# A change to a kernel

A Trainium2 kernel in Tile. Each change is traced through the code before it is run; then its result is given, and at the end why.

## The inputs

From the reference program:

~~~python
D_MODEL = 2048
BATCH = 1
SEQ = 256
DEPTH = 2
DEC_BATCH = 8
DEC_SEQ = 1
PAST_LEN = 2048
PAGE_SIZE = 128
N_MIXERS = 2
N_A = (DEPTH + N_MIXERS - 1) // N_MIXERS
N_B = DEPTH // N_MIXERS
HEAD_SIZE = 64
N_HEADS = D_MODEL // HEAD_SIZE
D_DECAY_LORA = max(32, int(round(1.8 * D_MODEL ** 0.5 / 32) * 32))
D_AAA_LORA = max(32, int(round(2.5 * D_MODEL ** 0.5 / 32) * 32))
D_GATE_LORA = max(32, int(round(0.6 * D_MODEL ** 0.8 / 32) * 32))
LNX_EPS = 64e-5
D_RNN = D_MODEL
LRU_BLOCKS = 8
LRU_BW = D_RNN // LRU_BLOCKS
LRU_CONV = 4
LRU_C = 8.0
D_FF = 11 * D_MODEL // 4
FFN_CONV = 3
NORM_EPS = 1e-6
N_MOD = 6
kernel_name = "hybrid_rwkv7_rglru_convffn_step"
~~~

The reference program's inputs, by name, type and shape:

~~~text
x_prompt: float32 [1, 256, 2048]
x_sample: float32 [8, 1, 2048]
c_prompt: float32 [1, 2048]
c_sample: float32 [8, 2048]
state_rwkv_wkv: float32 [1, 8, 32, 64, 64]
state_rwkv_shift: float32 [1, 8, 2048]
state_lru_h: float32 [1, 8, 2048]
state_lru_conv: float32 [1, 8, 3, 2048]
state_ffn_conv: float32 [2, 8, 2, 5632]
w_mod: float32 [2, 2048, 12288]
b_mod: float32 [2, 12288]
norm_g: float32 [2, 4, 2048]
rw_mix: float32 [1, 6, 2048]
rw_wr: float32 [1, 2048, 2048]
rw_wk: float32 [1, 2048, 2048]
rw_wv: float32 [1, 2048, 2048]
rw_wo: float32 [1, 2048, 2048]
rw_w0: float32 [1, 2048]
rw_w1: float32 [1, 2048, 96]
rw_w2: float32 [1, 96, 2048]
rw_a0: float32 [1, 2048]
rw_a1: float32 [1, 2048, 128]
rw_a2: float32 [1, 128, 2048]
rw_g1: float32 [1, 2048, 256]
rw_g2: float32 [1, 256, 2048]
rw_kk: float32 [1, 2048]
rw_ka: float32 [1, 2048]
rw_rk: float32 [1, 32, 64]
rw_lnx_g: float32 [1, 2048]
rw_lnx_b: float32 [1, 2048]
lru_w_in: float32 [1, 2048, 4096]
lru_b_in: float32 [1, 4096]
lru_conv_w: float32 [1, 4, 2048]
lru_conv_b: float32 [1, 2048]
lru_wa: float32 [1, 8, 256, 256]
lru_ba: float32 [1, 2048]
lru_wx: float32 [1, 8, 256, 256]
lru_bx: float32 [1, 2048]
lru_lambda: float32 [1, 2048]
lru_w_out: float32 [1, 2048, 2048]
ffn_w_gate: float32 [2, 2048, 5632]
ffn_w_up: float32 [2, 2048, 5632]
ffn_w_down: float32 [2, 5632, 2048]
ffn_conv_w: float32 [2, 3, 5632]
ffn_conv_b: float32 [2, 5632]
~~~

## The kernel

This version passes the check below. Parts that the changes do not touch are left out, as marked.

~~~python
import math
import numpy as np
import concourse.bass as bass
import concourse.tile as tile
from concourse import mybir
F32 = mybir.dt.float32
F32R = mybir.dt.float32r
AF = mybir.ActivationFunctionType
ALU = mybir.AluOpType
PSUM = bass.MemoryType.PSUM
DRAM = bass.MemoryType.DRAM
D = 2048
NCH = 16
TP = 256
NS = 8
T = TP + NS
DFF = 5632
NFF = 44
SEGS = [(0, 12), (12, 24), (24, 34), (34, 44)]
DECAY = math.exp(-0.5)
PAR = {}
def _par_layout():
    off = 0
    for name, n in (("bmod", 192), ("ng", 128), ("mix", 96), ("w0", 16), ("a0", 16), ("kk", 16),
                    ("ka", 16), ("rk", 16), ("lng", 16), ("lnb", 16), ("bin", 32), ("lcw", 64),
                    ("lcb", 16), ("lba", 16), ("lbx", 16), ("lam", 16), ("fcw", 264), ("fcb", 88)):
        PAR[name] = off
        off += n
    return off
NPAR = _par_layout()
CST = {}
# ... lines 32 to 36 left out
    def add(name, a):
        CST[name] = (sum(x.shape[1] for x in parts), a.shape[1])
        parts.append(a.astype(np.float32))
# ... lines 40 to 44 left out
    win = np.zeros((128, 134))
# ... lines 46 to 49 left out
    for jj in range(4):
# ... lines 51 to 62 left out
CONSTS = _consts()
NCST = CONSTS.shape[1]
def _main_pieces(W, mt_groups, k0, k1):
    out = []
    for g in mt_groups:
        cols = []
        for (w, m) in g:
            cols.append(W[w][k0 * 128:k1 * 128, m * 128:(m + 1) * 128])
        a = np.concatenate(cols, 1).reshape((k1 - k0) // 2, 2, 128, 512)
        out.append(a.transpose(0, 2, 1, 3).reshape(-1, 128, 1024))
    return out
def prepare(inp):
    A = {k: np.asarray(v) for k, v in inp.items()}
    f = np.float32
    X = {}
    def chm(a):
        return a.reshape(a.shape[0], -1, 128).transpose(2, 1, 0)
# ... lines 80 to 87 left out
    st = []
    w1 = np.concatenate([A["rw_w1"][0], np.zeros((D, 32), f)], 1)
    lw = np.concatenate([w1, A["rw_a1"][0], A["rw_g1"][0]], 1)
    st.append(lw.reshape(8, 2, 128, 512).transpose(0, 2, 1, 3).reshape(8, 128, 1024))
    g4 = [[(0, 4 * g + m) for m in range(4)] for g in range(4)]
    for nm in ("rw_wk", "rw_wv", "rw_wr", "rw_wo"):
        st += _main_pieces([A[nm][0]], g4, 0, 16)
    def ffn(i):
        r = []
        W = [A["ffn_w_gate"][i], A["ffn_w_up"][i]]
        for (a, b) in SEGS:
            r += _main_pieces(W, [[(0, m), (0, m + 1), (1, m), (1, m + 1)] for m in range(a, b, 2)], 0, 16)
            r += _main_pieces([A["ffn_w_down"][i]], g4, a, b)
        return r
# ... lines 102 to 113 left out
    st = np.concatenate(st, 0)
    X["wst"] = st.reshape(n // 2, 2, 128, 1024).transpose(0, 2, 1, 3).reshape(n // 2, 128, 2048)
    w2 = np.concatenate([A["rw_w2"][0], np.zeros((32, D), f)], 0)
    lu = np.stack([w2, A["rw_a2"][0], A["rw_g2"][0][:128], A["rw_g2"][0][128:]], 0)
# ... lines 118 to 120 left out
    def pr(a):
        cols.append(a.reshape(-1, 128).T)
# ... lines 123 to 125 left out
    for nm in ("rw_w0", "rw_a0", "rw_kk", "rw_ka", "rw_rk", "rw_lnx_g", "rw_lnx_b", "lru_b_in",
               "lru_conv_w", "lru_conv_b", "lru_ba", "lru_bx", "lru_lambda", "ffn_conv_w", "ffn_conv_b"):
# ... lines 128 to 133 left out
    X["slh"] = chm(A["state_lru_h"][0])
    X["slc"] = A["state_lru_conv"][0].reshape(8, 3, 16, 128).transpose(3, 1, 2, 0)
    X["sfc"] = A["state_ffn_conv"].reshape(2, 8, 2, 44, 128).transpose(0, 4, 2, 3, 1)
    X["swkv"] = A["state_rwkv_wkv"][0].reshape(8, 16, 2, 4, 16, 64).transpose(2, 3, 1, 0, 4, 5).reshape(8, 128, 1024)
    return {k: np.ascontiguousarray(v, dtype=f) for k, v in X.items()}
OUTS = dict(yT=(128, 16, T), shT=(128, 16, 9), pS=(16, 2, 64, 64), sS=(8, 128, 1024), lhT=(128, 16, 9),
            lcT=(128, 16, 11), lcS=(128, 2, 16, 8), fcT=(2, 128, 44, 10), fcS=(2, 128, 44, 8))
def finish(R):
    y = R["yT"].transpose(2, 1, 0).reshape(T, D)
    sh = R["shT"].transpose(2, 1, 0).reshape(9, D)
    lh = R["lhT"].transpose(2, 1, 0).reshape(9, D)
    lc = R["lcT"].transpose(2, 1, 0).reshape(11, D)
    lcs = R["lcS"].transpose(3, 1, 2, 0).reshape(8, 2, D)
    fc = R["fcT"].transpose(0, 3, 2, 1).reshape(2, 10, DFF)
    fcs = R["fcS"].transpose(0, 3, 2, 1).reshape(2, 8, DFF)
    pw = R["pS"].transpose(0, 1, 3, 2).reshape(1, 1, 32, 64, 64)
    sw = R["sS"].reshape(2, 4, 16, 8, 16, 64).transpose(3, 2, 0, 1, 4, 5).reshape(1, 8, 32, 64, 64)
    s_lc = np.concatenate([lcs, lc[3:, None]], 1)[None]
    s_fc = np.stack([fcs, fc[:, 2:]], 2)
    C = np.ascontiguousarray
    return (C(y[None, :TP]), C(y[TP:, None]), C(pw), C(sh[None, :1]), C(lh[None, :1]), C(lc[None, None, :3]),
            C(fc[:, None, :2]), C(sw), C(sh[None, 1:]), C(lh[None, 1:]), C(s_lc), C(s_fc))
class Pool_:
    def __init__(self, tc, **kw):
        self.cm = tc.tile_pool(**kw)
        self.p = self.cm.__enter__()
    def close(self):
        self.cm.__exit__(None, None, None)
    def __call__(self, shape, dt=F32, tag=None, bufs=None):
        return self.p.tile(shape, dt, name=tag, bufs=bufs)
def build(nc, tc, I, O, dbg=None):
    V, S, G, PE, SP = nc.vector, nc.scalar, nc.gpsimd, nc.tensor, nc.sync
    mult, add, sub = ALU.mult, ALU.add, ALU.subtract
# ... lines 167 to 169 left out
    drp = Pool_(tc, name="drp", bufs=1, space=DRAM)
    res = Pool_(tc, name="res", bufs=1, side="right")
    def bank():
        return psp([128, 512], F32, "bk", 7)
    cT = base([128, 16, 32], F32, "cT")
# ... lines 175 to 178 left out
    def cst(name):
        o, n = CST[name]
        return I["cst"][:, o:o + n]
    U0 = res([128, 16, T + 1], F32, "U0")
    U1 = res([128, 16, T], F32, "U1")
    G.dma_start(U0[:, :, 1:], I["xT"])
    G.dma_start(par, I["par"])
    G.dma_start(onesd, cst("onesd"))
    V.memset(epsn, 1e-6)
    V.memset(U0[:, :, 0:1], 0.0)
    def pv(name, i, n=1):
        o = PAR[name] + i
        return par[:, o:o + n]
# ... lines 192 to 194 left out
    def wm_mm(ps, raw, k0, nk, cols):
        for kk in range(nk):
            for g in range(4):
                PE.matmul(ps[32 * g:32 * g + 32, :cols], cs[:, k0 + kk, :],
                          raw[:, (kk * 4 + g) * cols:(kk * 4 + g + 1) * cols],
                          start=(k0 + kk == 0), stop=(k0 + kk == 15), skip_group_check=True)
    def mod_fin(tt, kind, layer, vec, gi, ch0, n, dst):
        b = pv("bmod", layer * 96 + vec * 16 + ch0, n)[:, :, None].to_broadcast([128, n, 9])
        V.tensor_tensor(dst, tt[:, :, :9], b, op=add)
        if kind == "sh":
            return
        g = pv("ng", (layer * 4 + gi) * 16 + ch0, n)[:, :, None].to_broadcast([128, n, 9])
        if kind == "sc":
            V.scalar_tensor_tensor(dst, dst, 1.0, g, op0=add, op1=mult)
        else:
            V.tensor_tensor(dst, dst, g, op=mult)
    wm_state = dict(i=0, ps=None)
    KIND = ["sh", "sc", "gt", "sh", "sc", "gt"]
    NGI = [None, 0, 1, None, 2, 3]
    def wm_pump(n):
        for _ in range(n):
            i = wm_state["i"]
            if i >= 160:
                return
            wm_state["i"] = i + 1
            v, k = divmod(i, 16)
            raw = wmp([128, 2048], F32, "wmraw", 2)
            SP.dma_start(raw, I["wmr"][i])
            if k == 0:
                wm_state["ps"] = psp([128, 512], F32, "wm", 1)
            wm_mm(wm_state["ps"], raw, k, 1, 512)
            if k == 15:
                layer, vec = (0, v + 2) if v < 4 else (1, v - 4)
                tt = wmp([128, 16, 32], F32, "wmtt", 1)
                V.transpose(tt.rearrange("p a b -> p (a b)"), wm_state["ps"])
                dst = base([128, 16, 9], F32, f"mod{layer}{vec}")
                modt[layer, vec] = dst
                mod_fin(tt, KIND[vec], layer, vec, NGI[vec], 0, 16, dst)
    NPC = I["wst"].shape[0] * 2
    stg = {}
    class Stream:
        def __init__(s):
            s.i = 0
            s.nl = 0
            s.ns = 0
            s.raws = {}
            s.sp = {}
            s.limit = 0
            s.rawset = set(range(8))
        def load_to(s, r):
            while s.nl <= r and 2 * s.nl < s.limit:
                t = stg["p"]([128, 2, 1024], F32, "raw", 3)
                SP.dma_start(t.rearrange("p a b -> p (a b)"), I["wst"][s.nl])
                s.raws[s.nl] = t
                s.nl += 1
# ... lines 250 to 263 left out
        def next(s):
            s.load_to(s.i // 2 + 2)
            s.split_to(s.i + 2)
            r = s.sp.pop(s.i)
            s.i += 1
            return r
    ws = Stream()
    def mm_piece(pss, pc, xh, xl, first, last):
        (h, l), kk = pc
        for m, ps in enumerate(pss):
            sl = slice(m * 128, m * 128 + 128)
            PE.matmul(ps[:, :T], h[:, kk, sl], xh, start=first, stop=False)
            PE.matmul(ps[:, :T], h[:, kk, sl], xl, start=False, stop=False)
            PE.matmul(ps[:, :T], l[:, kk, sl], xh, start=False, stop=last)
    def mm_group(nk, rhs):
        pss = [bank() for _ in range(4)]
        for q in range(nk // 2):
            pc = ws.next()
            for kk in range(2):
                k = 2 * q + kk
                xh, xl = rhs(k)
                mm_piece(pss, (pc, kk), xh, xl, k == 0, k == nk - 1)
        return pss
    def rstd_of(pool, src_list, tag):
        ps = bank()
        for i, s in enumerate(src_list):
            PE.matmul(ps[:, :T], onesd, s, start=(i == 0), stop=(i == len(src_list) - 1))
        sd = pool([128, T], F32, "sd", 1)
        S.activation(sd, ps[:, :T], AF.Sqrt, bias=epsn)
        rs = pool([128, T], F32, tag, 1)
        V.reciprocal(rs, sd)
        return rs
    def split(pool, src, dt_h, dt_l):
        S.copy(dt_h, src)
        V.tensor_sub(dt_l, src, dt_h.bitcast(F32))
    class NormPipe:
        def __init__(s, pool):
            s.pool = pool
            s.ps = bank()
            s.n = 0
        def push(s, ap):
            sq = s.pool([128, T], F32, "sq", 3)
            S.activation(sq, ap, AF.Square)
            PE.matmul(s.ps[:, :T], onesd, sq, start=(s.n == 0), stop=(s.n == 15))
            s.n += 1
        def rstd(s, tag):
            sd = s.pool([128, T], F32, "sd", 1)
            S.activation(sd, s.ps[:, :T], AF.Sqrt, bias=epsn)
            rs = s.pool([128, T], F32, tag, 1)
            V.reciprocal(rs, sd)
            return rs
    class SqAcc:
        def __init__(s, pool):
            s.pool = pool
            s.acc = pool([128, T], F32, "sqacc", 1)
            s.n = 0
        def push(s, ap):
            if s.n == 0:
                S.activation(s.acc, ap, AF.Square)
            else:
                sq = s.pool([128, T], F32, "sq", 3)
                S.activation(sq, ap, AF.Square)
                G.tensor_tensor(s.acc, s.acc, sq, op=add)
            s.n += 1
    def residual_and_h(pool, acc, gt, sc, sh, AH, AL, final=False):
# ... lines 329 to 350 left out
        for j in range(16):
# ... lines 352 to 354 left out
            split(pool, t, AH[:, j, :TP], AL[:, j, :TP])
    stg_pool = Pool_(tc, name="stg", bufs=1)
    stg["p"] = stg_pool
    vres = Pool_(tc, name="vres", bufs=1, side="right")
    U2 = vres([128, 16, T], F32, "U2")
    lw = vres([128, 4, T], F32, "lw")
    rn = vres([128, 4, T], F32, "rn")
    a1p = Pool_(tc, name="a1p", bufs=1, side="right")
    win = a1p([128, 134], F32, "win")
    G.dma_start(win, cst("win"))
# ... lines 365 to 374 left out
    def xx_of(j):
        t = a1p([128, T], F32, "xx", 3)
        G.tensor_tensor(t[:, :TP], U0[:, j, 0:TP], U0[:, j, 1:TP + 1], op=sub)
        G.tensor_tensor(t[:, TP:], st8[:, j], U0[:, j, TP + 1:], op=sub)
        return t
    def mix_of(j, m, xx):
        t = a1p([128, T], F32, "mx", 4)
        V.scalar_tensor_tensor(t, xx, pv("mix", m * 16 + j), U0[:, j, 1:], op0=mult, op1=add)
        return t
# ... lines 384 to 398 left out
        for jj in range(4):
# ... lines 400 to 404 left out
        for jj in range(4):
# ... lines 406 to 415 left out
    for m in (2, 3):
        S.activation(lw[:, m], pl[m][:, :T], AF.Sigmoid)
    def proj(mi, evac):
        ch = {}
        def rhs(k):
            if k not in ch:
                t = mix_of(k, mi, xx_of(k))
                h = a1p([128, T], F32R, "ah", 18)
                l = a1p([128, T], F32R, "al", 18)
                split(a1p, t, h, l)
                ch[k] = (h, l)
            return ch[k]
        for g in range(4):
            pss = mm_group(16, rhs)
            for m in range(4):
                evac(4 * g + m, pss[m])
    nps = {}
    def evac_k(m, ps):
        g, mm = divmod(m, 4)
        S.copy(U1[:, m], ps[:, :T])
        sq = a1p([128, T], F32, "sq", 3)
        S.activation(sq, ps[:, :T], AF.Square, scale=pv("kk", m))
        if mm == 0:
            nps[g] = bank()
        PE.matmul(nps[g][:, :T], win[:, 6 - 2 * mm:134 - 2 * mm], sq, start=(mm == 0), stop=(mm == 3))
        if mm == 3:
            sd = a1p([128, T], F32, "sd", 1)
            S.activation(sd, nps[g][:, :T], AF.Sqrt)
            V.tensor_scalar(sd, sd, 1e-12, None, op0=ALU.max)
            V.reciprocal(rn[:, g], sd)
    proj(2, evac_k)
    proj(3, lambda m, ps: S.copy(U2[:, m], ps[:, :T]))
    proj(0, lambda m, ps: S.copy(U0[:, m, 1:], ps[:, :T]))
    a1p.close()
    stg_pool.close()
    wk = Pool_(tc, name="wk", bufs=1, reuse_waits="tile")
    ident = wk([128, 128], F32, "ident")
    blk = wk([128, 128], F32, "blk")
    cen = wk([128, 128], F32, "cen")
    win = wk([128, 134], F32, "win")
    e4 = wk([128, 4, 128], F32, "e4")
    msi = wk([128, 128], F32, "msi")
    m16 = wk([128, 128], F32, "m16")
    m32 = wk([128, 128], F32, "m32")
    m64 = wk([128, 128], F32, "m64")
    scm = wk([128, 256], F32, "scm")
    for t, nm in ((ident, "ident"), (blk, "blk"), (cen, "cen"), (win, "win"), (msi, "msi"), (m16, "m16"),
                  (m32, "m32"), (m64, "m64"), (scm, "scan")):
        G.dma_start(t, cst(nm))
    G.dma_start(e4.rearrange("p a b -> p (a b)"), cst("e4"))
    hc = wk([128, 1], F32, "hc")
    V.memset(hc, -0.5 * DECAY)
# ... lines 468 to 472 left out
    V.tensor_scalar(omka, pv("ka", 0, 16), -1.0, 1.0, op0=mult, op1=add)
    def zeros(tag, n, cols=512):
        r = []
        for i in range(n):
            t = wk([128, cols // 128, 128], F32, f"{tag}{i}")
            G.memset(t, 0.0)
            r.append(t)
        return r
    bhs, khs, vis, mabs = zeros("bh", 1), zeros("kh", 1), zeros("vi", 1), zeros("mab", 2)
    HH = (slice(0, 64), slice(64, 128))
    def bc4(m):
        return m[:, None, :].to_broadcast([128, 4, 128])
    def bdm():
        return blk.rearrange("p (h x) -> p h x", h=2)
    Pd = {}
    def pair_prep(j):
        g, jj = divmod(j, 4)
        d = Pd[j] = {}
        lu = wk([128, 2, 128], F32, "lu", 2)
# ... lines 492 to 500 left out
        V.tensor_scalar(sg, sg, 0.5, 0.5, op0=mult, op1=add)
        cum = wk([128, TP], F32, "cum", 1)
        V.tensor_tensor_scan(cum, scm, sg, 0.0, op0=mult, op1=add)
        P = d["P"] = wk([128, 4, 65], F32, "P", 3)
        G.memset(P[:, :, 0:1], 1.0)
        c4 = cum.rearrange("p (c t) -> p c t", c=4)
        S.activation(P[:, :, 1:], c4, AF.Exp, scale=-DECAY)
        ip = wk([128, 4, 64], F32, "ip", 1)
        S.activation(ip, c4, AF.Exp, scale=DECAY)
        a = wk([128, TP], F32, "a", 1)
        S.activation(a, psa[:, :TP], AF.Tanh, bias=hw0[:, 16 + j:17 + j], scale=0.5)
        V.tensor_scalar(a, a, 0.5, 0.5, op0=mult, op1=add)
        kk = wk([128, 4, 64], F32, "kk", 1)
        kf = kk.rearrange("p c t -> p (c t)")
        K = U1[:, j, :TP]
        V.scalar_tensor_tensor(kf, K, pv("kk", j), psk[:, :TP], op0=mult, op1=mult)
        b = wk([128, 4, 64], F32, "b", 1)
        G.tensor_tensor(b.rearrange("p c t -> p (c t)"), kf, a, op=mult)
        k2 = wk([128, 4, 64], F32, "k2", 1)
        k2f = k2.rearrange("p c t -> p (c t)")
        V.tensor_scalar(k2f, a, pv("ka", j), omka[:, j:j + 1], op0=mult, op1=add)
        G.tensor_tensor(k2f, k2f, K, op=mult)
        AR = d["AR"] = wk([128, 4, 128], F32, "AR", 3)
        V.scalar_tensor_tensor(AR[:, :, :64], P[:, :, :64], -1.0, kk, op0=mult, op1=mult)
        r4 = U0[:, j, 1:TP + 1].rearrange("p (c t) -> p c t", c=4)
        V.tensor_tensor(AR[:, :, 64:], P[:, :, 1:], r4, op=mult)
        bh, kh, vi = bhs[0], khs[0], vis[0]
        v4 = U2[:, j, :TP].rearrange("p (c t) -> p c t", c=4)
        for h in range(2):
            V.tensor_tensor(bh[HH[h], :, HH[h]], b[HH[h]], ip[HH[h]], op=mult)
            V.tensor_tensor(kh[HH[h], :, HH[h]], k2[HH[h]], ip[HH[h]], op=mult)
            S.copy(vi[HH[h], :, HH[h]], v4[HH[h]])
        rk = wk([128, TP], F32, "sg", 1)
        V.scalar_tensor_tensor(rk, U0[:, j, 1:TP + 1], pv("rk", j), k2f, op0=mult, op1=mult)
        psb = bank()
        PE.matmul(psb[:, :TP], blk, rk, start=True, stop=True)
        bon = d["bon"] = wk([128, TP], F32, "bon", 5)
        V.tensor_tensor(bon, psb[:, :TP], U2[:, j, :TP], op=mult)
        pg = bank()
        for c in range(4):
            PE.matmul(pg[:, c * 128:c * 128 + 128], bh[:, c], AR[:, c], start=True, stop=True)
        pg4 = pg.rearrange("p (c x) -> p c x", c=4)
        mab = d["mab"] = mabs[j % 2]
        for h in range(2):
            V.tensor_tensor(mab[HH[h], :, HH[h]], pg4[HH[h], :, :64],
                            msi[HH[h], None, :64].to_broadcast([64, 4, 64]), op=mult)
        scr = drp([8, 4160], F32, "scr", 3)
        for h in range(2):
            dst = bass.AP(tensor=scr.tensor, offset=scr.offset + h * 4160, ap=[[64, 64], [8320, 4], [1, 64]])
            SP.dma_start(dst, mab[HH[h], :, HH[h]])
        Z = d["Z"] = wk([128, 4, 128], F32, "Z", 2)
        V.tensor_tensor(Z[:, :, :64], pg4[:, :, 64:], msi[:, None, 64:].to_broadcast([128, 4, 64]), op=mult)
        pk = bank()
        for c in range(4):
            PE.matmul(pk[:, c * 128:c * 128 + 128], kh[:, c], AR[:, c], start=True, stop=True)
        KQ = d["KQ"] = wk([128, 4, 192], F32, "KQ", 2)
        V.tensor_tensor(KQ[:, :, :128], pk.rearrange("p (c x) -> p c x", c=4), bc4(msi), op=mult)
        for src, dst in ((bh, Z[:, :, 64:]), (kh, KQ[:, :, 128:])):
            pt = bank()
            for c in range(4):
                PE.transpose(pt[:, c * 128:c * 128 + 128], src[:, c], ident)
            p4 = pt.rearrange("p (c x) -> p c x", c=4)
            for h in range(2):
                S.copy(dst[HH[h]], p4[HH[h], :, HH[h]])
        pt = bank()
        for c in range(4):
            PE.transpose(pt[:, c * 128:c * 128 + 128], vi[:, c], ident)
        Vb = d["Vb"] = wk([128, 4, 128], F32, "Vb", 2)
        S.copy(Vb, pt.rearrange("p (c x) -> p c x", c=4))
        mb = wk([32, 16, 16], F32, "mb", 2)
        src = bass.AP(tensor=scr.tensor, offset=scr.offset, ap=[[1040, 32], [64, 16], [1, 16]])
        SP.dma_start(mb, src)
        xs = wk([32, 2, 16, 16], F32, "xs", 2)
# ... lines 574 to 585 left out
        dst = bass.AP(tensor=sx.tensor, offset=sx.offset, ap=[[256, 32], [8192, 2], [1, 256]])
        SP.dma_start(dst, xs)
        xc = d["xc"] = wk([128, 8, 16], F32, "xc", 2)
        src = bass.AP(tensor=sx.tensor, offset=sx.offset, ap=[[16, 128], [2048, 8], [1, 16]])
        SP.dma_start(xc, src)
    def mm4(lhs, rhs):
        ps = bank()
        for c in range(4):
            PE.matmul(ps[:, c * 128:c * 128 + 128], lhs[:, c], rhs[:, c], start=True, stop=True)
        return ps.rearrange("p (c x) -> p c x", c=4)
    def pair_levels(j):
        d = Pd[j]
        xc, mab, Z = d["xc"], d["mab"], d["Z"]
        X = wk([128, 4, 128], F32, "X", 1)
        XT = wk([128, 4, 128], F32, "XT", 1)
        for x, t in ((0, X), (1, XT)):
            V.tensor_tensor(t.rearrange("p c (b u) -> p c b u", b=8),
                            xc[:, 4 * x:4 * x + 4, None, :].to_broadcast([128, 4, 8, 16]),
                            m16.rearrange("p (b u) -> p b u", b=8)[:, None].to_broadcast([128, 4, 8, 16]), op=mult)
        T1 = wk([128, 4, 128], F32, "T", 1)
        V.tensor_tensor(T1, mm4(mab, X), bc4(m32), op=mult)
        X2 = wk([128, 4, 128], F32, "X2", 1)
        V.tensor_tensor(X2, X, mm4(XT, T1), op=add)
        T2 = wk([128, 4, 128], F32, "T", 1)
        V.tensor_tensor(T2, mm4(mab, X2), bc4(m64), op=mult)
        Fm = wk([128, 4, 128], F32, "X", 1)
        S.copy(Fm, mm4(X2, Z))
        E = d["E"] = wk([128, 4, 128], F32, "E", 2)
        V.tensor_tensor(E, Fm, mm4(T2, Fm), op=add)
    def pair_seq(j):
        d = Pd[j]
        AR, KQ, Vb, E, P = d["AR"], d["KQ"], d["Vb"], d["E"], d["P"]
        Y = d["Y"] = wk([128, TP], F32, "Y", 5)
        St = None
        for c in range(4):
            sq = bank()
            PE.matmul(sq[:, :192], Vb[:, c], KQ[:, c], start=True, stop=False, skip_group_check=True)
            if St is not None:
                PE.matmul(sq[:, :128], St, AR[:, c], start=False, stop=False, skip_group_check=True)
            rt = wk([128, 2, 64], F32, "rt", 2)
            V.tensor_tensor(rt, sq[:, None, :64].to_broadcast([128, 2, 64]), bdm(), op=mult)
            pr = bank()
            PE.transpose(pr[:, :128], rt.rearrange("p a b -> p (a b)"), ident)
            rb = wk([128, 128], F32, "rb", 2)
            S.copy(rb, pr[:, :128])
            PE.matmul(sq[:, 64:192], rb, E[:, c], start=False, stop=True, skip_group_check=True)
            S.copy(Y[:, c * 64:c * 64 + 64], sq[:, 64:128])
            ds = wk([128, 2, 64], F32, "ds", 2)
            V.tensor_tensor(ds, sq[:, None, 128:192].to_broadcast([128, 2, 64]), bdm(), op=mult)
            pd = bank()
            PE.transpose(pd[:, :128], ds.rearrange("p a b -> p (a b)"), ident)
            Sn = wk([128, 128], F32, "St", 3)
            pc = P[:, c, 64:65]
            if St is None:
                V.tensor_scalar(Sn, pd[:, :128], pc, None, op0=mult)
            else:
                V.tensor_tensor(Sn, St, pd[:, :128], op=add)
                V.tensor_scalar(Sn, Sn, pc, None, op0=mult)
            St = Sn
        for h in range(2):
            G.dma_start(O["pS"][j, h], St[HH[h], HH[h]])
    def gn_group(g):
        dl = []
        var = bank()
        for jj in range(4):
            d = Pd[4 * g + jj]
            ps = bank()
            PE.matmul(ps[:, :TP], cen, d["Y"], start=True, stop=True)
            dd = wk([128, TP], F32, "dd", 4)
            S.copy(dd, ps[:, :TP])
            sq = wk([128, TP], F32, "gsq", 1)
            S.activation(sq, ps[:, :TP], AF.Square)
            PE.matmul(var[:, :TP], win[:, 6 - 2 * jj:134 - 2 * jj], sq, start=(jj == 0), stop=(jj == 3))
            dl.append(dd)
        sd = wk([128, TP], F32, "gsd", 1)
        S.activation(sd, var[:, :TP], AF.Sqrt, bias=epsl, scale=1.0 / 64)
        V.reciprocal(sd, sd)
        for jj in range(4):
            j = 4 * g + jj
            d = Pd.pop(j)
            ps = bank()
            PE.matmul(ps[:, :TP], e4[:, jj], sd, start=True, stop=True)
            dd = dl[jj]
            V.tensor_tensor(dd, dd, ps[:, :TP], op=mult)
            V.tensor_scalar(dd, dd, pv("lng", j), pv("lnb", j), op0=mult, op1=add)
            G.tensor_tensor(dd, dd, d["bon"], op=add)
            lu = wk([128, 2, 128], F32, "lu2", 2)
            SP.dma_start(lu.rearrange("p a b -> p (a b)"), I["lup"][j][:, 256:])
            pg = bank()
            for m in range(2):
                PE.matmul(pg[:, :TP], lu[:, m], lw[:, 2 + m, :TP], start=(m == 0), stop=(m == 1))
            V.tensor_tensor(U0[:, j, 1:TP + 1], dd, pg[:, :TP], op=mult)
    sm = {}
    def sample_prep():
        prow = wk([128, 7, 128], F32, "prow")
        G.dma_start(prow, bass.AP(tensor=I["prow"].tensor, offset=I["prow"].offset,
                                  ap=[[7 * 128, 16], [0, 8], [1, 7 * 128]]))
        l8 = wk([128, 4, 32], F32, "l8")
        V.memset(l8, 0.0)
        V.tensor_copy(l8[:, :, :8], lw[:, :, TP:])
        low = []
        for m in range(3):
            ps = bank()
            kk = [(m, 0)] if m < 2 else [(2, 0), (3, 1)]
            for (q, i) in kk:
                raw = wmp([128, 2048], F32, "wmraw", 2)
                SP.dma_start(raw, I["lups"][q])
                for c in range(4):
                    PE.matmul(ps[32 * c:32 * c + 32, :], l8[:, q], raw[:, c * 512:c * 512 + 512],
                              start=(i == 0), stop=(q in (0, 1, 3)), skip_group_check=True)
            t = wk([128, 1024], F32, "smt", 2)[:, :512]
            V.tensor_copy(t, ps)
            dt = drp([8, D], F32, f"sd{m}")
            for c in range(4):
                SP.dma_start(dt[:, c * 512:c * 512 + 512], t[32 * c:32 * c + 8])
            o = wk([128, 128], F32, f"so{m}")
            SP.dma_start(o, bass.AP(tensor=dt.tensor, offset=dt.offset, ap=[[128, 16], [D, 8], [1, 128]]))
            low.append(o)
        tr = []
        for n, src in (("r", U0[:, :, TP + 1:]), ("k", U1[:, :, TP:]), ("v", U2[:, :, TP:])):
            c = wk([128, 16, 8], F32, "c8", 1)
            G.tensor_copy(c, src)
            ps = bank()
            PE.transpose(ps[:, :128], c.rearrange("p a b -> p (a b)"), ident)
            t = wk([128, 128], F32, "s" + n)
            V.tensor_copy(t, ps[:, :128])
            tr.append(t)
        r, k, v = tr
        w, a, g = low
        V.tensor_tensor(w, w, prow[:, 0], op=add)
        S.activation(w, w, AF.Tanh, scale=0.5)
        S.activation(w, w, AF.Exp, bias=hc, scale=-0.5 * DECAY)
        V.tensor_tensor(a, a, prow[:, 1], op=add)
        S.activation(a, a, AF.Tanh, scale=0.5)
        V.tensor_scalar(a, a, 0.5, 0.5, op0=mult, op1=add)
        kk = wk([128, 128], F32, "skk")
        b = wk([128, 128], F32, "sb")
        V.tensor_tensor(kk, k, prow[:, 2], op=mult)
        V.tensor_tensor(b, kk, kk, op=mult)
        n2 = wk([128, 2], F32, "sn2", 2)
        V.tensor_reduce(n2, b.rearrange("p (h x) -> p h x", h=2), axis=mybir.AxisListType.X, op=add)
        S.activation(n2, n2, AF.Sqrt)
        V.tensor_scalar(n2, n2, 1e-12, None, op0=ALU.max)
        V.reciprocal(n2, n2)
        k3 = kk.rearrange("p (h x) -> p h x", h=2)
        V.tensor_tensor(k3, k3, n2[:, :, None].to_broadcast([128, 2, 64]), op=mult)
        V.tensor_tensor(b, kk, a, op=mult)
        V.scalar_tensor_tensor(a, a, -1.0, prow[:, 3], op0=add, op1=mult)
        V.scalar_tensor_tensor(k, a, 1.0, k, op0=add, op1=mult)
        y = wk([128, 128], F32, "sy")
        sm.update(r=r, k=k, v=v, d=w, g=g, kk=kk, b=b, y=y, prow=prow, a=a)
    def sample_piece(i):
        h, vq = divmod(i, 4)
        sl = slice(64 * h, 64 * h + 64)
        vs = slice(64 * h + 16 * vq, 64 * h + 16 * vq + 16)
        def row(t):
            return t[:, None, sl].to_broadcast([128, 16, 64])
        def col(t):
            return t[:, :, None].to_broadcast([128, 16, 64])
        st = wk([128, 16, 64], F32, "ss", 2)
        SP.dma_start(st.rearrange("p a b -> p (a b)"), I["swkv"][i])
        m = wk([128, 1024], F32, "smt", 2).rearrange("p (a b) -> p a b", a=16)
        sa = wk([128, 16], F32, "ssa", 2)
        V.tensor_tensor(m, st, row(sm["kk"]), op=mult)
        V.tensor_reduce(sa, m, axis=mybir.AxisListType.X, op=add)
        G.tensor_tensor(st, st, row(sm["d"]), op=mult)
        V.tensor_tensor(m, row(sm["b"]), col(sa), op=mult)
        V.tensor_tensor(st, st, m, op=sub)
        m = wk([128, 1024], F32, "smt", 2).rearrange("p (a b) -> p a b", a=16)
        G.tensor_tensor(m, row(sm["k"]), col(sm["v"][:, vs]), op=mult)
        V.tensor_tensor(st, st, m, op=add)
        SP.dma_start(O["sS"][i], st.rearrange("p a b -> p (a b)"))
        V.tensor_tensor(m, st, row(sm["r"]), op=mult)
        V.tensor_reduce(sm["y"][:, vs], m, axis=mybir.AxisListType.X, op=add)
    def sample_end():
        y, r, k, v, g, prow = sm["y"], sm["r"], sm["k"], sm["v"], sm["g"], sm["prow"]
        y3 = y.rearrange("p (h x) -> p h x", h=2)
        mu = wk([128, 2], F32, "sn2", 2)
        V.tensor_reduce(mu, y3, axis=mybir.AxisListType.X, op=add)
        V.tensor_scalar(mu, mu, 1.0 / 64, None, op0=mult)
        V.tensor_tensor(y3, y3, mu[:, :, None].to_broadcast([128, 2, 64]), op=sub)
        q = wk([128, 128], F32, "skk2")
        q3 = q.rearrange("p (h x) -> p h x", h=2)
        V.tensor_tensor(q, y, y, op=mult)
        V.tensor_reduce(mu, q3, axis=mybir.AxisListType.X, op=add)
        S.activation(mu, mu, AF.Sqrt, bias=epsl, scale=1.0 / 64)
        V.reciprocal(mu, mu)
        V.tensor_tensor(y3, y3, mu[:, :, None].to_broadcast([128, 2, 64]), op=mult)
        V.tensor_tensor(y, y, prow[:, 5], op=mult)
        V.tensor_tensor(y, y, prow[:, 6], op=add)
        V.tensor_tensor(q, r, k, op=mult)
        V.tensor_tensor(q, q, prow[:, 4], op=mult)
        b2 = wk([128, 2], F32, "sn2", 2)
        V.tensor_reduce(b2, q3, axis=mybir.AxisListType.X, op=add)
        V.tensor_tensor(q3, v.rearrange("p (h x) -> p h x", h=2), b2[:, :, None].to_broadcast([128, 2, 64]), op=mult)
        V.tensor_tensor(y, y, q, op=add)
        V.tensor_tensor(y, y, g, op=mult)
        ps = bank()
        PE.transpose(ps[:, :128], y, ident)
        V.tensor_copy(U0[:, :, TP + 1:], ps[:, :128].rearrange("p (j b) -> p j b", j=16))
    for it in range(17):
        if it < 16:
            pair_prep(it)
        if it >= 1:
            pair_levels(it - 1)
            pair_seq(it - 1)
            if it % 4 == 0:
                gn_group(it // 4 - 1)
        if it == 0:
            sample_prep()
        if 2 <= it < 10:
            sample_piece(it - 2)
        if it == 11:
            sample_end()
        wm_pump(6)
    wk.close()
    vres.close()
    stg_pool = Pool_(tc, name="stg2", bufs=1, reuse_waits="tile")
    stg["p"] = stg_pool
    ws.limit = NPC
    a2p = Pool_(tc, name="a2p", bufs=1, side="right", reuse_waits="tile")
    ch = {}
    def rhs_o(k):
        if k not in ch:
            h = a2p([128, T], F32R, "ah", 16)
            l = a2p([128, T], F32R, "al", 16)
            split(a2p, U0[:, k, 1:], h, l)
            ch[k] = (h, l)
        return ch[k]
    def out_proj(pool, rhs):
        acc = SqAcc(pool)
        for g in range(4):
            pss = mm_group(16, rhs)
            for m in range(4):
                S.copy(U1[:, 4 * g + m], pss[m][:, :T])
                acc.push(pss[m][:, :T])
        return acc
# ... lines 823 to 830 left out
    def ffn(layer, pool, AH, AL, pump):
# ... lines 832 to 834 left out
        ss = pool([128, 44, 8], F32, "fss")
# ... lines 836 to 838 left out
        G.tensor_tensor(ss, ss, t8, op=add)
# ... lines 840 to 879 left out
        return acc
    fp = Pool_(tc, name="fp0", bufs=1, side="right", reuse_waits="tile")
    AH = fp([128, 16, T], F32R, "AH")
    AL = fp([128, 16, T], F32R, "AL")
# ... lines 884 to 887 left out
    fp.close()
    lp = Pool_(tc, name="lp", bufs=1, side="right", reuse_waits="tile")
    AH = lp([128, 16, T], F32R, "AH")
    AL = lp([128, 16, T], F32R, "AL")
# ... lines 892 to 898 left out
    S.activation(e1, e1, AF.Exp, scale=-1.0)
    V.tensor_scalar(e2, e1, 2.0, None, op0=add)
    V.reciprocal(e2, e2)
    V.tensor_tensor(e1, e1, e2, op=mult)
    V.tensor_tensor(e2, e1, e1, op=mult)
    V.memset(e3, 1.0 / 17)
    for n in range(15, 0, -2):
        V.tensor_tensor(e3, e3, e2, op=mult)
        V.tensor_scalar(e3, e3, 1.0 / n, None, op0=add)
    V.tensor_tensor(e3, e3, e1, op=mult)
    V.tensor_scalar(e1, lam, -1.0, 0.0, op0=mult, op1=ALU.max)
    V.scalar_tensor_tensor(sp8, e3, 2.0, e1, op0=mult, op1=add)
    V.tensor_scalar(sp8, sp8, 8.0, None, op0=mult)
# ... lines 912 to 918 left out
    def b8(a):
        return a[:, :, None].to_broadcast([128, 16, 8])
# ... lines 921 to 923 left out
        G.tensor_tensor(ls, ls, l8, op=add)
# ... lines 925 to 994 left out
    lp.close()
    fp = Pool_(tc, name="fp1", bufs=1, side="right", reuse_waits="tile")
    AH = fp([128, 16, T], F32R, "AH")
    AL = fp([128, 16, T], F32R, "AL")
# ... lines 999 to 1001 left out
    for q in range(4):
        SP.dma_start(O["yT"][:, 4 * q:4 * q + 4], U0[:, 4 * q:4 * q + 4, 1:])
    fp.close()
    stg_pool.close()
    res.close()
    drp.close()
    psp.close()
    wmp.close()
    base.close()
def kernel(**inputs):
    import concourse.bacc as bacc
    from concourse.bass_utils import run_bass_kernel_spmd
    X = prepare(inputs)
    nc = bacc.Bacc("TRN2", target_bir_lowering=False, num_devices=1)
    I = {k: nc.dram_tensor("in_" + k, v.shape, F32, kind="ExternalInput").ap() for k, v in X.items()}
    O = {k: nc.dram_tensor("out_" + k, s, F32, kind="ExternalOutput").ap() for k, s in OUTS.items()}
    with tile.TileContext(nc) as tc:
        build(nc, tc, I, O)
    r = run_bass_kernel_spmd(nc, [{"in_" + k: v for k, v in X.items()}], core_ids=[0])
    return finish({k: np.asarray(r.results[0]["out_" + k]) for k in OUTS})
~~~

## The check

Each version is built for the chip and then run in the instruction-level simulator with its race detector on. The run must end, and the outputs must be finite and agree with the reference within bounds. A version can fail by a data race, a semaphore race, a deadlock, NaN or inf, wrong values, a read of memory that it has not written, or a refusal by the build. The simulator fills memory that was never written with NaN and refuses most reads of bytes that still belong to an earlier tile. Tile gives a tile its slot at its first write; tiles of one tag take their slots in the order in which the code first writes them, while other ready work may be reordered; a deadlock over slots is found when the kernel is built.

## Change 1, to the kernel above

~~~diff
--- before.py
+++ after.py
@@ -180,7 +180,6 @@
         o, n = CST[name]
         return I["cst"][:, o:o + n]
     U0 = res([128, 16, T + 1], F32, "U0")
-    U1 = res([128, 16, T], F32, "U1")
     G.dma_start(U0[:, :, 1:], I["xT"])
     G.dma_start(par, I["par"])
     G.dma_start(onesd, cst("onesd"))
@@ -356,7 +355,10 @@
     stg_pool = Pool_(tc, name="stg", bufs=1)
     stg["p"] = stg_pool
     vres = Pool_(tc, name="vres", bufs=1, side="right")
-    U2 = vres([128, 16, T], F32, "U2")
+    K8 = vres([128, 16, 8], F32, "K8")
+    V8 = vres([128, 16, 8], F32, "V8")
+    Kd = drp([16, 128, TP], F32, "Kd")
+    Vd = drp([16, 128, TP], F32, "Vd")
     lw = vres([128, 4, T], F32, "lw")
     rn = vres([128, 4, T], F32, "rn")
     a1p = Pool_(tc, name="a1p", bufs=1, side="right")
@@ -430,9 +432,14 @@
             for m in range(4):
                 evac(4 * g + m, pss[m])
     nps = {}
+    def spill(m, ps, dst, d8):
+        t = a1p([128, T], F32, "sp", 3)
+        S.copy(t, ps[:, :T])
+        G.tensor_copy(d8[:, m], t[:, TP:])
+        SP.dma_start(dst[m], t[:, :TP])
     def evac_k(m, ps):
         g, mm = divmod(m, 4)
-        S.copy(U1[:, m], ps[:, :T])
+        spill(m, ps, Kd, K8)
         sq = a1p([128, T], F32, "sq", 3)
         S.activation(sq, ps[:, :T], AF.Square, scale=pv("kk", m))
         if mm == 0:
@@ -444,7 +451,7 @@
             V.tensor_scalar(sd, sd, 1e-12, None, op0=ALU.max)
             V.reciprocal(rn[:, g], sd)
     proj(2, evac_k)
-    proj(3, lambda m, ps: S.copy(U2[:, m], ps[:, :T]))
+    proj(3, lambda m, ps: spill(m, ps, Vd, V8))
     proj(0, lambda m, ps: S.copy(U0[:, m, 1:], ps[:, :T]))
     a1p.close()
     stg_pool.close()
@@ -452,14 +459,13 @@
     ident = wk([128, 128], F32, "ident")
     blk = wk([128, 128], F32, "blk")
     cen = wk([128, 128], F32, "cen")
-    win = wk([128, 134], F32, "win")
     e4 = wk([128, 4, 128], F32, "e4")
     msi = wk([128, 128], F32, "msi")
     m16 = wk([128, 128], F32, "m16")
     m32 = wk([128, 128], F32, "m32")
     m64 = wk([128, 128], F32, "m64")
     scm = wk([128, 256], F32, "scm")
-    for t, nm in ((ident, "ident"), (blk, "blk"), (cen, "cen"), (win, "win"), (msi, "msi"), (m16, "m16"),
+    for t, nm in ((ident, "ident"), (blk, "blk"), (cen, "cen"), (msi, "msi"), (m16, "m16"),
                   (m32, "m32"), (m64, "m64"), (scm, "scan")):
         G.dma_start(t, cst(nm))
     G.dma_start(e4.rearrange("p a b -> p (a b)"), cst("e4"))
@@ -478,7 +484,7 @@
             G.memset(t, 0.0)
             r.append(t)
         return r
-    bhs, khs, vis, mabs = zeros("bh", 1), zeros("kh", 1), zeros("vi", 1), zeros("mab", 2)
+    bhs, khs, vis, mabs = zeros("bh", 2), zeros("kh", 2), zeros("vi", 2), zeros("mab", 4)
     HH = (slice(0, 64), slice(64, 128))
     def bc4(m):
         return m[:, None, :].to_broadcast([128, 4, 128])
@@ -501,7 +507,7 @@
         V.tensor_scalar(sg, sg, 0.5, 0.5, op0=mult, op1=add)
         cum = wk([128, TP], F32, "cum", 1)
         V.tensor_tensor_scan(cum, scm, sg, 0.0, op0=mult, op1=add)
-        P = d["P"] = wk([128, 4, 65], F32, "P", 3)
+        P = d["P"] = wk([128, 4, 65], F32, "P", 5)
         G.memset(P[:, :, 0:1], 1.0)
         c4 = cum.rearrange("p (c t) -> p c t", c=4)
         S.activation(P[:, :, 1:], c4, AF.Exp, scale=-DECAY)
@@ -512,7 +518,10 @@
         V.tensor_scalar(a, a, 0.5, 0.5, op0=mult, op1=add)
         kk = wk([128, 4, 64], F32, "kk", 1)
         kf = kk.rearrange("p c t -> p (c t)")
-        K = U1[:, j, :TP]
+        K = wk([128, TP], F32, "kj", 2)
+        SP.dma_start(K, Kd[j])
+        vj = wk([128, TP], F32, "vj", 2)
+        SP.dma_start(vj, Vd[j])
         V.scalar_tensor_tensor(kf, K, pv("kk", j), psk[:, :TP], op0=mult, op1=mult)
         b = wk([128, 4, 64], F32, "b", 1)
         G.tensor_tensor(b.rearrange("p c t -> p (c t)"), kf, a, op=mult)
@@ -520,12 +529,12 @@
         k2f = k2.rearrange("p c t -> p (c t)")
         V.tensor_scalar(k2f, a, pv("ka", j), omka[:, j:j + 1], op0=mult, op1=add)
         G.tensor_tensor(k2f, k2f, K, op=mult)
-        AR = d["AR"] = wk([128, 4, 128], F32, "AR", 3)
+        AR = d["AR"] = wk([128, 4, 128], F32, "AR", 5)
         V.scalar_tensor_tensor(AR[:, :, :64], P[:, :, :64], -1.0, kk, op0=mult, op1=mult)
         r4 = U0[:, j, 1:TP + 1].rearrange("p (c t) -> p c t", c=4)
         V.tensor_tensor(AR[:, :, 64:], P[:, :, 1:], r4, op=mult)
-        bh, kh, vi = bhs[0], khs[0], vis[0]
-        v4 = U2[:, j, :TP].rearrange("p (c t) -> p c t", c=4)
+        bh, kh, vi = bhs[j % 2], khs[j % 2], vis[j % 2]
+        v4 = vj.rearrange("p (c t) -> p c t", c=4)
         for h in range(2):
             V.tensor_tensor(bh[HH[h], :, HH[h]], b[HH[h]], ip[HH[h]], op=mult)
             V.tensor_tensor(kh[HH[h], :, HH[h]], k2[HH[h]], ip[HH[h]], op=mult)
@@ -535,12 +544,12 @@
         psb = bank()
         PE.matmul(psb[:, :TP], blk, rk, start=True, stop=True)
         bon = d["bon"] = wk([128, TP], F32, "bon", 5)
-        V.tensor_tensor(bon, psb[:, :TP], U2[:, j, :TP], op=mult)
+        V.tensor_tensor(bon, psb[:, :TP], vj, op=mult)
         pg = bank()
         for c in range(4):
             PE.matmul(pg[:, c * 128:c * 128 + 128], bh[:, c], AR[:, c], start=True, stop=True)
         pg4 = pg.rearrange("p (c x) -> p c x", c=4)
-        mab = d["mab"] = mabs[j % 2]
+        mab = d["mab"] = mabs[j % 4]
         for h in range(2):
             V.tensor_tensor(mab[HH[h], :, HH[h]], pg4[HH[h], :, :64],
                             msi[HH[h], None, :64].to_broadcast([64, 4, 64]), op=mult)
@@ -548,12 +557,12 @@
         for h in range(2):
             dst = bass.AP(tensor=scr.tensor, offset=scr.offset + h * 4160, ap=[[64, 64], [8320, 4], [1, 64]])
             SP.dma_start(dst, mab[HH[h], :, HH[h]])
-        Z = d["Z"] = wk([128, 4, 128], F32, "Z", 2)
+        Z = d["Z"] = wk([128, 4, 128], F32, "Z", 4)
         V.tensor_tensor(Z[:, :, :64], pg4[:, :, 64:], msi[:, None, 64:].to_broadcast([128, 4, 64]), op=mult)
         pk = bank()
         for c in range(4):
             PE.matmul(pk[:, c * 128:c * 128 + 128], kh[:, c], AR[:, c], start=True, stop=True)
-        KQ = d["KQ"] = wk([128, 4, 192], F32, "KQ", 2)
+        KQ = d["KQ"] = wk([128, 4, 192], F32, "KQ", 4)
         V.tensor_tensor(KQ[:, :, :128], pk.rearrange("p (c x) -> p c x", c=4), bc4(msi), op=mult)
         for src, dst in ((bh, Z[:, :, 64:]), (kh, KQ[:, :, 128:])):
             pt = bank()
@@ -565,7 +574,7 @@
         pt = bank()
         for c in range(4):
             PE.transpose(pt[:, c * 128:c * 128 + 128], vi[:, c], ident)
-        Vb = d["Vb"] = wk([128, 4, 128], F32, "Vb", 2)
+        Vb = d["Vb"] = wk([128, 4, 128], F32, "Vb", 4)
         S.copy(Vb, pt.rearrange("p (c x) -> p c x", c=4))
         mb = wk([32, 16, 16], F32, "mb", 2)
         src = bass.AP(tensor=scr.tensor, offset=scr.offset, ap=[[1040, 32], [64, 16], [1, 16]])
@@ -596,45 +605,45 @@
     def pair_levels(j):
         d = Pd[j]
         xc, mab, Z = d["xc"], d["mab"], d["Z"]
-        X = wk([128, 4, 128], F32, "X", 1)
-        XT = wk([128, 4, 128], F32, "XT", 1)
+        X = wk([128, 4, 128], F32, "X", 3)
+        XT = wk([128, 4, 128], F32, "XT", 2)
         for x, t in ((0, X), (1, XT)):
             V.tensor_tensor(t.rearrange("p c (b u) -> p c b u", b=8),
                             xc[:, 4 * x:4 * x + 4, None, :].to_broadcast([128, 4, 8, 16]),
                             m16.rearrange("p (b u) -> p b u", b=8)[:, None].to_broadcast([128, 4, 8, 16]), op=mult)
-        T1 = wk([128, 4, 128], F32, "T", 1)
+        T1 = wk([128, 4, 128], F32, "T", 2)
         V.tensor_tensor(T1, mm4(mab, X), bc4(m32), op=mult)
-        X2 = wk([128, 4, 128], F32, "X2", 1)
+        X2 = wk([128, 4, 128], F32, "X2", 2)
         V.tensor_tensor(X2, X, mm4(XT, T1), op=add)
-        T2 = wk([128, 4, 128], F32, "T", 1)
+        T2 = wk([128, 4, 128], F32, "T", 2)
         V.tensor_tensor(T2, mm4(mab, X2), bc4(m64), op=mult)
-        Fm = wk([128, 4, 128], F32, "X", 1)
+        Fm = wk([128, 4, 128], F32, "X", 3)
         S.copy(Fm, mm4(X2, Z))
         E = d["E"] = wk([128, 4, 128], F32, "E", 2)
         V.tensor_tensor(E, Fm, mm4(T2, Fm), op=add)
     def pair_seq(j):
         d = Pd[j]
         AR, KQ, Vb, E, P = d["AR"], d["KQ"], d["Vb"], d["E"], d["P"]
-        Y = d["Y"] = wk([128, TP], F32, "Y", 5)
+        Y = d["Y"] = wk([128, TP], F32, "Y", 3)
         St = None
         for c in range(4):
             sq = bank()
             PE.matmul(sq[:, :192], Vb[:, c], KQ[:, c], start=True, stop=False, skip_group_check=True)
             if St is not None:
                 PE.matmul(sq[:, :128], St, AR[:, c], start=False, stop=False, skip_group_check=True)
-            rt = wk([128, 2, 64], F32, "rt", 2)
+            rt = wk([128, 2, 64], F32, "rt", 3)
             V.tensor_tensor(rt, sq[:, None, :64].to_broadcast([128, 2, 64]), bdm(), op=mult)
             pr = bank()
             PE.transpose(pr[:, :128], rt.rearrange("p a b -> p (a b)"), ident)
-            rb = wk([128, 128], F32, "rb", 2)
+            rb = wk([128, 128], F32, "rb", 3)
             S.copy(rb, pr[:, :128])
             PE.matmul(sq[:, 64:192], rb, E[:, c], start=False, stop=True, skip_group_check=True)
             S.copy(Y[:, c * 64:c * 64 + 64], sq[:, 64:128])
-            ds = wk([128, 2, 64], F32, "ds", 2)
+            ds = wk([128, 2, 64], F32, "ds", 3)
             V.tensor_tensor(ds, sq[:, None, 128:192].to_broadcast([128, 2, 64]), bdm(), op=mult)
             pd = bank()
             PE.transpose(pd[:, :128], ds.rearrange("p a b -> p (a b)"), ident)
-            Sn = wk([128, 128], F32, "St", 3)
+            Sn = wk([128, 128], F32, "St", 6)
             pc = P[:, c, 64:65]
             if St is None:
                 V.tensor_scalar(Sn, pd[:, :128], pc, None, op0=mult)
@@ -644,37 +653,28 @@
             St = Sn
         for h in range(2):
             G.dma_start(O["pS"][j, h], St[HH[h], HH[h]])
-    def gn_group(g):
-        dl = []
+    def pair_out(j):
+        d = Pd.pop(j)
+        ps = bank()
+        PE.matmul(ps[:, :TP], cen, d["Y"], start=True, stop=True)
+        dd = wk([128, TP], F32, "dd", 2)
+        S.copy(dd, ps[:, :TP])
+        sq = wk([128, TP], F32, "gsq", 1)
+        S.activation(sq, ps[:, :TP], AF.Square)
         var = bank()
-        for jj in range(4):
-            d = Pd[4 * g + jj]
-            ps = bank()
-            PE.matmul(ps[:, :TP], cen, d["Y"], start=True, stop=True)
-            dd = wk([128, TP], F32, "dd", 4)
-            S.copy(dd, ps[:, :TP])
-            sq = wk([128, TP], F32, "gsq", 1)
-            S.activation(sq, ps[:, :TP], AF.Square)
-            PE.matmul(var[:, :TP], win[:, 6 - 2 * jj:134 - 2 * jj], sq, start=(jj == 0), stop=(jj == 3))
-            dl.append(dd)
+        PE.matmul(var[:, :TP], blk, sq, start=True, stop=True)
         sd = wk([128, TP], F32, "gsd", 1)
         S.activation(sd, var[:, :TP], AF.Sqrt, bias=epsl, scale=1.0 / 64)
         V.reciprocal(sd, sd)
-        for jj in range(4):
-            j = 4 * g + jj
-            d = Pd.pop(j)
-            ps = bank()
-            PE.matmul(ps[:, :TP], e4[:, jj], sd, start=True, stop=True)
-            dd = dl[jj]
-            V.tensor_tensor(dd, dd, ps[:, :TP], op=mult)
-            V.tensor_scalar(dd, dd, pv("lng", j), pv("lnb", j), op0=mult, op1=add)
-            G.tensor_tensor(dd, dd, d["bon"], op=add)
-            lu = wk([128, 2, 128], F32, "lu2", 2)
-            SP.dma_start(lu.rearrange("p a b -> p (a b)"), I["lup"][j][:, 256:])
-            pg = bank()
-            for m in range(2):
-                PE.matmul(pg[:, :TP], lu[:, m], lw[:, 2 + m, :TP], start=(m == 0), stop=(m == 1))
-            V.tensor_tensor(U0[:, j, 1:TP + 1], dd, pg[:, :TP], op=mult)
+        G.tensor_tensor(dd, dd, sd, op=mult)
+        V.tensor_scalar(dd, dd, pv("lng", j), pv("lnb", j), op0=mult, op1=add)
+        G.tensor_tensor(dd, dd, d["bon"], op=add)
+        lu = wk([128, 2, 128], F32, "lu2", 2)
+        SP.dma_start(lu.rearrange("p a b -> p (a b)"), I["lup"][j][:, 256:])
+        pg = bank()
+        for m in range(2):
+            PE.matmul(pg[:, :TP], lu[:, m], lw[:, 2 + m, :TP], start=(m == 0), stop=(m == 1))
+        V.tensor_tensor(U0[:, j, 1:TP + 1], dd, pg[:, :TP], op=mult)
     sm = {}
     def sample_prep():
         prow = wk([128, 7, 128], F32, "prow")
@@ -702,9 +702,11 @@
             SP.dma_start(o, bass.AP(tensor=dt.tensor, offset=dt.offset, ap=[[128, 16], [D, 8], [1, 128]]))
             low.append(o)
         tr = []
-        for n, src in (("r", U0[:, :, TP + 1:]), ("k", U1[:, :, TP:]), ("v", U2[:, :, TP:])):
-            c = wk([128, 16, 8], F32, "c8", 1)
-            G.tensor_copy(c, src)
+        for n, src in (("r", U0[:, :, TP + 1:]), ("k", K8), ("v", V8)):
+            c = src
+            if n == "r":
+                c = wk([128, 16, 8], F32, "c8", 1)
+                G.tensor_copy(c, src)
             ps = bank()
             PE.transpose(ps[:, :128], c.rearrange("p a b -> p (a b)"), ident)
             t = wk([128, 128], F32, "s" + n)
@@ -783,23 +785,25 @@
         ps = bank()
         PE.transpose(ps[:, :128], y, ident)
         V.tensor_copy(U0[:, :, TP + 1:], ps[:, :128].rearrange("p (j b) -> p j b", j=16))
-    for it in range(17):
+    SKEW = 3
+    for it in range(16 + SKEW):
         if it < 16:
             pair_prep(it)
-        if it >= 1:
-            pair_levels(it - 1)
-            pair_seq(it - 1)
-            if it % 4 == 0:
-                gn_group(it // 4 - 1)
+        if it >= SKEW:
+            pair_levels(it - SKEW)
+            pair_seq(it - SKEW)
+            pair_out(it - SKEW)
         if it == 0:
             sample_prep()
         if 2 <= it < 10:
             sample_piece(it - 2)
         if it == 11:
             sample_end()
-        wm_pump(6)
+        wm_pump(5)
     wk.close()
     vres.close()
+    u1p = Pool_(tc, name="u1p", bufs=1, side="right", reuse_waits="tile")
+    U1 = u1p([128, 16, T], F32, "U1")
     stg_pool = Pool_(tc, name="stg2", bufs=1, reuse_waits="tile")
     stg["p"] = stg_pool
     ws.limit = NPC
@@ -1003,6 +1007,7 @@
         SP.dma_start(O["yT"][:, 4 * q:4 * q + 4], U0[:, 4 * q:4 * q + 4, 1:])
     fp.close()
     stg_pool.close()
+    u1p.close()
     res.close()
     drp.close()
     psp.close()
~~~

### Trace

1. Hunks in order.
 - `U1` leaves `res`. `U2` leaves `vres`; `K8`, `V8` (512 B per partition each) and DRAM tiles `Kd`, `Vd` arrive.
 - `spill` adds tag `sp` (3) in `a1p`, with an S copy, a G copy and an SP DMA.
 - `win` leaves `wk`.
 - `zeros`: bh, kh, vi 1 to 2, mab 2 to 4, indexed `j % 2` and `j % 4`.
 - `pair_prep`: P, AR 3 to 5; Z, KQ, Vb 2 to 4; new `kj`, `vj` (2 each).
 - `pair_levels`: X 1 to 3; XT, T, X2 1 to 2.
 - `pair_seq`: Y 5 to 3; rt, rb, ds 2 to 3; St 3 to 6.
 - `gn_group` becomes `pair_out`, with dd 4 to 2 and the variance through `blk`.
 - `sample_prep` transposes K8 and V8 directly.
 - SKEW is 3 over 19 trips; `wm_pump(5)`.
 - `U1` is created in `u1p` after `vres.close()` and closed before `res`.

2. Spill. `S.copy(t, ps[:, :T])` fills 264 columns; `G.tensor_copy(d8[:, m], t[:, TP:])` takes the last 8, SBUF to SBUF, legal for GpSimd. `SP.dma_start(dst[m], t[:, :TP])` writes [128, 256]. m runs 0..15, so all of Kd, Vd, K8 and V8 are written before `K` and `vj` load `Kd[j]`, `Vd[j]`. These are Tile tiles accessed under their own names, so the write-then-read edge is tracked. `evac_k` still squares from PSUM, after the copy and on the same engine. Nothing unwritten here.

3. Is any printed reader of the old names left? `r4` uses U0; `bon` and `v4` use `vj`; `k2f` uses `K`; sample uses K8 and V8. `out_proj` writes U1 after it is rebound. Some of `pair_prep` and the lines around the first stage are left out; nothing printed breaks.

4. Does `blk` give the same variance? Before, `win` collected per-head sums and `e4` broadcast them. `blk` serves as the 0/1 mask in `bdm()` and as the per-head sum in `psb`, so `blk` times sq gives each row its own head's sum, and `scale=1.0 / 64` makes the mean. `sd` is then [128, TP] in SBUF, so `G.tensor_tensor(dd, dd, sd, op=mult)` touches no PSUM. Equal in value.

5. Slots under SKEW 3. Before `pair_levels(0)` come prep 0, 1, 2, 3. P and AR need 4 of 5; Z, KQ, Vb 4 of 4; bon 4 of 5; mab indices 0..3. At prep 4, `mabs[0]`, Z and KQ are reused after levels and seq 0. A middle trip, it = 10: prep 10, levels 7, live 7..10. The last, it = 18: levels 15 only. These counts close.

6. `xc` keeps bufs 2 while four prep calls precede its first reader. Does that lock? xc2's load needs xc0 released by `pair_levels(0)`. That call's banks come, in tag `bk`, after those of prep 2 and prep 3. The printed prep matmuls and transposes feed from bh, kh, vi, AR, rk, ident and blk, none from xc. So banks of prep 3 can be written and evacuated with xc2 pending, and levels 0 follows as ready work. xc2 holds its DRAM source, not a bank. Then xc3 waits on levels 1, behind prep 4 whose banks need Z0 and KQ0 freed by trip 3. No cycle in printed lines; 574 to 585 are left out.

7. PSUM: `sq` in `pair_seq` keeps one accumulation per bank, and `bank()` still has 7. `var` is now one start/stop matmul per j. Fine.

8. Does SBUF space hold? Freed outside `wk`: U1 and U2, 16896 each, less K8 and V8 1024, giving 32768. Added in `wk`: zeros 5 × 2048 = 10240; P 2080; AR 4096; kj, vj 4096; Z 4096; KQ 6144; Vb 4096; X 4096; XT, T, X2 6144; rt, rb, ds 1536; St 1536; less Y 2048, dd 2048, win 536. That is 43528. Net growth is 10760 bytes per partition, so the total must be formed.

9. `wk` after the change, bytes per partition.
 - Constants: seven at 512, e4 2048, scm 1024, small ones about 224: 6880.
 - zeros 20480, total 27360. lu 2048, sg/cum/a 3072, ip/kk/b/k2 4096: 36576.
 - P 5200, kj and vj 4096, AR 10240, bon 5120: 61232.
 - Z 8192, KQ 12288, Vb 8192, mb 2048, xs 4096, xc 1024: 97072.
 - X 6144, XT, T, X2, E 16384, Y 3072: 122672.
 - rt/rb/ds 4608, St 3072, dd 2048, gsq and gsd 2048, lu2 2048: 136496.
 - Sample tiles: prow 3584, l8 512, smt 8192, so 1536, c8 512, sr/sk/sv 1536, skk and sb 1024, sy 512, ss 8192, skk2 512, small about 192: 162800.

10. Live beside `wk`: `wmp` (closed only at the end), 2 × 8192 + 2048 = 18432; U0 16 × 265 × 4 = 16960; `vres` 1024 + 4224 + 4224 = 9472; `base` with cT 2048, par 1040 × 4 = 4160, ten mod tiles 5760, and cs 2048 and onesd 512 by their use, 14528. The sum is 162800 + 18432 + 16960 + 9472 + 14528 = 222192, without left-out tiles. The Trainium skill (SBUF page) gives 224 KiB active less 16 KiB for the DMA-descriptor scratch, about 208 KiB = 212992. The total is about 9200 over.

11. Cross-check on the passing version: 222192 − 10760 = about 211430, under 212992 by some 1.5 KiB. So the limit and the sum agree with a build that succeeds before the change, and its single-buffered bh, X and T fit a nearly full partition. The left-out tiles would have to sit in that slack; they can only raise the new total. If the builder allowed all 229376 bytes the new sum would fit, which is the remaining doubt.

12. Can `u1p` relieve this? It is created after `wk.close()` and `vres.close()`, so U1 is not counted above. After that its 16896 bytes return as in the old layout, and it is popped before `res`, in stack order.

13. Weighing: data flow, masks, slot counts and banks hold in the printed lines; the `xc` depth delays loads without a cycle. The fault found is space: `wk` grows 43.5 KB against 32.8 KB freed, in a phase that was almost full. A pool that does not fit is met at build time, before any simulation. The likely forecast is a refusal for lack of SBUF.

Verdict before the run: the build refuses it (chance of passing: 33 in 100).

### Result

The version was refused by the build.

~~~text
ValueError: Not enough space for pool "wk" with 159.59375 kb per partition, max_allocated=0 in MemoryType.SB. There was 149.8125 kb per partition left
  Pool allocated at kernel.py:159
  line 1024, in kernel: build(nc, tc, I, O)
  line 1015, in build: base.close()
  line 161, in close: self.cm.__exit__(None, None, None)
~~~

## Trying a fix

Steps 8 to 11 found this. The message's 159.59375 kb for `wk` against 149.8125 kb left is a shortage of 9.78125 kb, or 10016 bytes per partition. The repair trims spare copies, keeping SKEW 3 and the spill.

~~~diff
--- before.py
+++ after.py
@@ -485,5 +485,5 @@
             r.append(t)
         return r
-    bhs, khs, vis, mabs = zeros("bh", 2), zeros("kh", 2), zeros("vi", 2), zeros("mab", 4)
+    bhs, khs, vis, mabs = zeros("bh", 2), zeros("kh", 2), zeros("vi", 1), zeros("mab", 4)
     HH = (slice(0, 64), slice(64, 128))
     def bc4(m):
@@ -508,5 +508,5 @@
         cum = wk([128, TP], F32, "cum", 1)
         V.tensor_tensor_scan(cum, scm, sg, 0.0, op0=mult, op1=add)
-        P = d["P"] = wk([128, 4, 65], F32, "P", 5)
+        P = d["P"] = wk([128, 4, 65], F32, "P", 4)
         G.memset(P[:, :, 0:1], 1.0)
         c4 = cum.rearrange("p (c t) -> p c t", c=4)
@@ -530,9 +530,9 @@
         V.tensor_scalar(k2f, a, pv("ka", j), omka[:, j:j + 1], op0=mult, op1=add)
         G.tensor_tensor(k2f, k2f, K, op=mult)
-        AR = d["AR"] = wk([128, 4, 128], F32, "AR", 5)
+        AR = d["AR"] = wk([128, 4, 128], F32, "AR", 4)
         V.scalar_tensor_tensor(AR[:, :, :64], P[:, :, :64], -1.0, kk, op0=mult, op1=mult)
         r4 = U0[:, j, 1:TP + 1].rearrange("p (c t) -> p c t", c=4)
         V.tensor_tensor(AR[:, :, 64:], P[:, :, 1:], r4, op=mult)
-        bh, kh, vi = bhs[j % 2], khs[j % 2], vis[j % 2]
+        bh, kh, vi = bhs[j % 2], khs[j % 2], vis[0]
         v4 = vj.rearrange("p (c t) -> p c t", c=4)
         for h in range(2):
@@ -544,5 +544,5 @@
         psb = bank()
         PE.matmul(psb[:, :TP], blk, rk, start=True, stop=True)
-        bon = d["bon"] = wk([128, TP], F32, "bon", 5)
+        bon = d["bon"] = wk([128, TP], F32, "bon", 4)
         V.tensor_tensor(bon, psb[:, :TP], vj, op=mult)
         pg = bank()
@@ -595,5 +595,5 @@
         dst = bass.AP(tensor=sx.tensor, offset=sx.offset, ap=[[256, 32], [8192, 2], [1, 256]])
         SP.dma_start(dst, xs)
-        xc = d["xc"] = wk([128, 8, 16], F32, "xc", 2)
+        xc = d["xc"] = wk([128, 8, 16], F32, "xc", 4)
         src = bass.AP(tensor=sx.tensor, offset=sx.offset, ap=[[16, 128], [2048, 8], [1, 16]])
         SP.dma_start(xc, src)
@@ -606,5 +606,5 @@
         d = Pd[j]
         xc, mab, Z = d["xc"], d["mab"], d["Z"]
-        X = wk([128, 4, 128], F32, "X", 3)
+        X = wk([128, 4, 128], F32, "X", 2)
         XT = wk([128, 4, 128], F32, "XT", 2)
         for x, t in ((0, X), (1, XT)):
@@ -612,11 +612,11 @@
                             xc[:, 4 * x:4 * x + 4, None, :].to_broadcast([128, 4, 8, 16]),
                             m16.rearrange("p (b u) -> p b u", b=8)[:, None].to_broadcast([128, 4, 8, 16]), op=mult)
-        T1 = wk([128, 4, 128], F32, "T", 2)
+        T1 = wk([128, 4, 128], F32, "T", 1)
         V.tensor_tensor(T1, mm4(mab, X), bc4(m32), op=mult)
         X2 = wk([128, 4, 128], F32, "X2", 2)
         V.tensor_tensor(X2, X, mm4(XT, T1), op=add)
-        T2 = wk([128, 4, 128], F32, "T", 2)
+        T2 = wk([128, 4, 128], F32, "T", 1)
         V.tensor_tensor(T2, mm4(mab, X2), bc4(m64), op=mult)
-        Fm = wk([128, 4, 128], F32, "X", 3)
+        Fm = wk([128, 4, 128], F32, "X", 2)
         S.copy(Fm, mm4(X2, Z))
         E = d["E"] = wk([128, 4, 128], F32, "E", 2)
@@ -644,5 +644,5 @@
             pd = bank()
             PE.transpose(pd[:, :128], ds.rearrange("p a b -> p (a b)"), ident)
-            Sn = wk([128, 128], F32, "St", 6)
+            Sn = wk([128, 128], F32, "St", 4)
             pc = P[:, c, 64:65]
             if St is None:
~~~

The cuts are P 1056 (1040 padded to a multiple of 32), AR, X, T and vi 2048 each, bon and St 1024 each: 11296 bytes. Raising xc to 4, to match the four preps before its first reader, returns 1024. The net 10272 exceeds 10016 by only 256. Pair 4 reuses P, AR and bon after `pair_out(0)`, so code order stays feasible. The thin margin and faults that the refusal hid, perhaps around left-out lines, remain; passing is likely. Chance of passing: 82 in 100.

The patched version passed the check.

The run confirms that the trimmed slots fit and that the simulated outputs agree; the patched version was not run on a chip. The patch cures the fault, keeping SKEW 3 and the spill. It gives up the change's second `vi` and `T` buffers and part of the deeper `P`, `AR`, `X` and `St`, and takes one slot of `bon`. The `xc` hunk is not proven necessary. Returning `kh` to one tile would give 2048 more bytes.

## Why change 1 failed

The limit is the one the Trainium skill gives on its SBUF page, the active partition less the DMA-descriptor scratch: the pools open together must fit it, each with all the slots of all its tags. Before the change, single copies of `bh`, `kh`, `vi`, `X`, `XT`, `T` and `X2` kept the phase within it, with about 744 bytes spare by the trace's net growth.

On a chip. The build refuses this version, so no program exists and nothing reaches a chip.

The trace in hindsight. Steps 8 to 11 decided it by adding up the partition in bytes. Step 10's "about 9200 over" is short of the true shortage: step 9's 162800 is 624 low, and the space left plus the 59392 bytes counted beside `wk` is 212800, which is 192 under the limit used. Step 11's "some 1.5 KiB" of slack is about 744 bytes. Its closing doubt, a builder allowing 229376 bytes, is settled by that same 212800. Step 6's slot order for `xc` stays untested: the first build stopped before it, and the patched version has four slots.

To carry over. When a change frees resident SBUF tiles to deepen the tags of a pool, total the extra slots in bytes per partition against what was freed, and check the net against the spare room under about 208 KiB.
